# A change to a kernel

A Trainium2 kernel in Tile for eight cores. Each change is traced through the code before it is run; then its result is given, and at the end why.

## The inputs

From the reference program:

~~~python
D_MODEL = 1024
BATCH = 1
SEQ = 256
DEPTH = 1
DEC_BATCH = 1
DEC_SEQ = 2048
PAST_LEN = 256
GRID_W = 64
N_HEADS_A = 8
HEAD_DIM = 64
W_A = N_HEADS_A * HEAD_DIM
W_B = 512
CONV_K = 31
CONV_PAD = CONV_K // 2
WIN_R_MAX = 8
WIN_C = 16
EPS = 1e-6
PROJ_SPLITS = (W_A, 2 * W_A, 3 * W_A, 4 * W_A, 4 * W_A + 2 * W_B, 4 * W_A + 3 * W_B)
D_IN = 4 * W_A + 3 * W_B + 2 * D_MODEL
kernel_name = "gated_natten_conformer_prefix_diffusion"
_drawn_inputs = setup_float32
def setup_float32(seed: int = 0) -> dict:
    key = jax.random.key(0)
    ks = jax.random.split(key, 20)
    n = jax.random.normal
    f32 = jnp.float32
    return {
        "x_prompt": n(ks[0], (BATCH, SEQ, D_MODEL), f32),
        "x_sample": n(ks[1], (DEC_BATCH, DEC_SEQ, D_MODEL), f32),
        "cache_k": n(ks[2], (DEC_BATCH, DEPTH, PAST_LEN, N_HEADS_A, HEAD_DIM), f32),
        "cache_v": n(ks[3], (DEC_BATCH, DEPTH, PAST_LEN, N_HEADS_A, HEAD_DIM), f32),
        "c": n(ks[4], (DEC_BATCH, D_MODEL), f32),
        "c_ctx": n(ks[5], (D_MODEL,), f32),
        "rms_g": 1.0 + 0.1 * n(ks[6], (DEPTH, D_MODEL), f32),
        "w_ada": 0.5 * D_MODEL ** -0.5 * n(ks[7], (DEPTH, D_MODEL, 3 * D_MODEL), f32),
        "b_ada": 0.01 * n(ks[8], (DEPTH, 3 * D_MODEL), f32),
        "w_in": D_MODEL ** -0.5 * n(ks[9], (DEPTH, D_MODEL, D_IN), f32),
        "b_in": 0.01 * n(ks[10], (DEPTH, D_IN), f32),
        "rel_bias": 0.1 * n(ks[11], (DEPTH, N_HEADS_A, 2 * WIN_R_MAX - 1, 2 * WIN_C - 1), f32),
        "dw_w": CONV_K ** -0.5 * n(ks[12], (DEPTH, CONV_K, W_B), f32),
        "dw_b": 0.01 * n(ks[13], (DEPTH, W_B), f32),
        "ln_g": 1.0 + 0.1 * n(ks[14], (DEPTH, W_B), f32),
        "ln_b": 0.01 * n(ks[15], (DEPTH, W_B), f32),
        "w_proj_a": W_A ** -0.5 * n(ks[16], (DEPTH, W_A, D_MODEL), f32),
        "w_proj_b": W_B ** -0.5 * n(ks[17], (DEPTH, W_B, D_MODEL), f32),
        "w_out": D_MODEL ** -0.5 * n(ks[18], (DEPTH, D_MODEL, D_MODEL), f32),
        "final_g": 1.0 + 0.1 * n(ks[19], (D_MODEL,), f32),
    }
def setup_float32(seed=0):
    import zlib
    import numpy as np
    out = dict(_drawn_inputs(seed))
    spreads = {}
    factors = {'cache_k': 8.0,
     'cache_v': 7.398,
     'b_ada': 4.474,
     'b_in': 6.309,
     'rel_bias': 64.0,
     'dw_b': 8.0,
     'ln_g': 7.644,
     'ln_b': 64.0}
    for name, (base, spread) in spreads.items():
        noise = np.random.default_rng([zlib.crc32(name.encode()), seed]).standard_normal(out[name].shape)
        drawn = base * np.exp(spread * noise) if base else spread * noise
        out[name] = __import__('jax').numpy.asarray(drawn.astype(out[name].dtype))
    for name, factor in factors.items():
        out[name] = (out[name] * factor).astype(out[name].dtype)
    return out
def setup_inputs():
    return {k: jnp.asarray(v).astype(jnp.bfloat16) for k, v in setup_float32(0).items()}
~~~

## The kernel

This version passes the check below. Parts that the changes do not touch are left out, as marked.

~~~python
import concourse.bass as bass
import concourse.tile as tile
from concourse import mybir
from concourse.expressions_rust import smax, smin
from concourse.replica_groups import get_cc_xor_peer_info
BF = mybir.dt.bfloat16
F32 = mybir.dt.float32
I32 = mybir.dt.int32
AF = mybir.ActivationFunctionType
OP = mybir.AluOpType
AX = mybir.AxisListType
ALL = ("core_a", "core_b", "hbm")
GROUPS = [list(range(8))]
NEG = -1.0e30
EPS = 1e-6
KW = (0, 8, 24, 32)
def input_shard_spec():
    return {
        "w_ada": (None, None, ALL),
        "b_ada": (None, ALL),
        "rel_bias": (None, ALL, None, None),
        "cache_k": (None, None, None, ALL, None),
        "cache_v": (None, None, None, ALL, None),
    }
def kernel(tc, ins, outs):
    from contextlib import ExitStack
    with ExitStack() as ctx:
        _body(ctx, tc, ins, outs)
def _body(ctx, tc, ins, outs):
    nc = tc.nc
    V, S, P, T = nc.vector, nc.scalar, nc.gpsimd, nc.tensor
    ET = mybir.EngineType
    one = ctx.enter_context(tc.sbuf_pool(name="one", bufs=1))
    wp = ctx.enter_context(tc.sbuf_pool(name="wp", bufs=7))
    wk = ctx.enter_context(tc.sbuf_pool(name="wk", bufs=2))
    ps = ctx.enter_context(tc.psum_pool(name="ps", bufs=2))
    SYNC = mybir.DependencyInfo(mybir.DependencyClass.Sync, mybir.DependencyReason.DATA)
    def after(inst, dep):
        tc.add_manual_dep(inst.ins, dep.ins.name, SYNC, reason="bus order")
    def st(shape, dt, name, tag=None):
        return one.tile(shape, dt, name=name, tag=tag or name)
    def mm_ps(name="mmps"):
        return ps.tile([128, 512], F32, name=name, tag="mm", bufs=2)
    def s_ps(shape, dt, name="sps"):
        return ps.tile(shape, dt, name=name, tag="s", bufs=2)
    def pt_ps(shape, dt, name="ptps"):
        return ps.tile(shape, dt, name=name, tag="pt", bufs=1)
    def o_ps(shape, dt, name="ops"):
        return ps.tile(shape, dt, name=name, tag="o", bufs=1)
# ... lines 50 to 54 left out
    def wchunk(c0, name, dep=None):
        t = wp.tile([128, 8, 512], BF, name=name, tag="w")
        d = nc.sync.dma_start(out=t[:], in_=w_in_v[:, :, c0:c0 + 512])
        if dep is not None:
            after(d, dep)
        return t
# ... lines 61 to 68 left out
    S.dma_start(out=rows[8:16, :], in_=ins["c_ctx"][:].rearrange("(k p) -> k p", p=128))
    P.dma_start(out=rows[16:19, :], in_=ins["b_ada"][0].rearrange("(k p) -> k p", p=128))
    P.dma_start(out=rows[19:27, :], in_=ins["rms_g"][0].rearrange("(k p) -> k p", p=128))
# ... lines 72 to 75 left out
    P.affine_select(out=ident[:], in_=ident[:], compare_op=OP.not_equal, fill=1.0, base=0,
                    pattern=[[-1, 128]], channel_multiplier=1)
# ... lines 78 to 84 left out
    wz = wk.tile([128, 1536], BF, name="wz", tag="sb", bufs=2)
    V.memset(wz[:, 0:640], 0.0)
    VC = st([128, 2, 65], BF, "VC")
# ... lines 88 to 91 left out
    xs = st([128, 2, 1024], BF, "xs")
    for i in range(2):
        nc.sync.dma_start(out=xs[:, i, :], in_=xs_in[bass.ds(pid * 256 + 128 * i, 128), :])
    w_v = wp.tile([128, 8, 512], BF, name="w_v", tag="w")
# ... lines 96 to 98 left out
    tpad = nc.dram_tensor("tpad", [872], BF)
    P.dma_start(out=tpad[264:729].unsqueeze(0), in_=ins["rel_bias"][0, 0].rearrange("a b -> (a b)").unsqueeze(0))
    P.dma_start(out=tpad[0:264].unsqueeze(0), in_=zrow[:, 0:264])
    P.dma_start(out=tpad[729:872].unsqueeze(0), in_=zrow[:, 0:143])
    L = st([128, 640], BF, "L")
    nh = st([128, 3], F32, "nh")
# ... lines 105 to 119 left out
    S.dma_start(out=rows[27:35, :].rearrange("k (a p) -> k a p", a=2),
                in_=b_in[0:1024].rearrange("(a k p) -> k a p", a=2, p=64))
    S.dma_start(out=rows[35:71, :], in_=b_in[1024:5632].rearrange("(k p) -> k p", p=128))
# ... lines 123 to 126 left out
    def heat(n):
        ph = mm_ps("ph")
        for _ in range(n):
            T.matmul(ph[:], lhsT=wz[:, 0:128], rhs=wz[:, 128:640], start=True, stop=True)
# ... lines 131 to 142 left out
    inc = cc.remote_dma_broadcast_einops(modall[:], modm[:].rearrange("p a b -> p (a b)"),
                                         remote_sem=cc.sems[0], repeat="R p f -> S p R f")
    cc.wait_inc(cc.sems[0], inc, acquire=[modall[:]])
    modcc.__exit__(None, None, None)
    heat(9)
    after(nc.sync.dma_start(out=w_v[:, 4:8, :], in_=w_in_v[:, 4:8, 1024:1536]), i_mod)
# ... lines 149 to 161 left out
    def junk_t():
        return wk.tile([128, 1024], BF, name="junk", tag="pr", bufs=2)
# ... lines 164 to 179 left out
    pxs = [ps.tile([128, 2, 512], BF, name="px", tag="mm", bufs=2), ps.tile([128, 1, 512], BF, name="px", tag="mm", bufs=2),
# ... lines 181 to 192 left out
    P.affine_select(out=flip[:], in_=flip[:], compare_op=OP.not_equal, fill=1.0, base=-127,
                    pattern=[[1, 128]], channel_multiplier=1)
    P.affine_select(out=repm[:], in_=repm[:], compare_op=OP.not_equal, fill=1.0, base=0,
                    pattern=[[0, 8], [-1, 16]], channel_multiplier=1)
    P.affine_select(out=cm[:, 0], in_=cm[:, 0], compare_op=OP.is_ge, fill=NEG, base=8,
                    pattern=[[1, 32]], channel_multiplier=-1)
    P.affine_select(out=cm[:, 0, 16:32], in_=cm[:, 0, 16:32], compare_op=OP.is_ge, fill=NEG, base=7 - 16,
                    pattern=[[-1, 16]], channel_multiplier=1)
    P.affine_select(out=cm[:, 1], in_=cm[:, 1], compare_op=OP.is_ge, fill=NEG, base=0,
                    pattern=[[1, 32]], channel_multiplier=-1)
    P.affine_select(out=cm[:, 1], in_=cm[:, 1], compare_op=OP.is_ge, fill=NEG, base=15,
                    pattern=[[-1, 32]], channel_multiplier=1)
    P.affine_select(out=cm[:, 2, 0:16], in_=cm[:, 2, 0:16], compare_op=OP.is_ge, fill=NEG, base=-8,
                    pattern=[[1, 16]], channel_multiplier=-1)
    P.affine_select(out=cm[:, 2], in_=cm[:, 2], compare_op=OP.is_ge, fill=NEG, base=23,
                    pattern=[[-1, 32]], channel_multiplier=1)
    for rt, lo, n, base, step, cmul in ((0, 0, 16, 15, 16, -1), (0, 0, 16, 112, -16, 1),
                                        (1, 0, 16, 15, 16, -1), (1, 12, 4, 112, -16, 1),
                                        (2, 4, 4, 15 - 64, 16, -1), (2, 0, 16, 176, -16, 1)):
        P.affine_select(out=rm[:, rt, lo:lo + n], in_=rm[:, rt, lo:lo + n], compare_op=OP.is_ge, fill=NEG,
                        base=base + step * lo, pattern=[[step, n]], channel_multiplier=cmul)
    bias = st([128, 3, 3, 768], BF, "bias", "bias")
# ... lines 215 to 228 left out
    def bias_flip(ct, off, D, rts):
        pb = s_ps([128, 512], F32, "pb")
        u0 = off + 1 + 31 * (D + 1)
        view = bass.AP(Lr.tensor, Lr.offset + u0, [list(Lr.ap[0]), [31, 16], [1, 32]])
        T.matmul(pb[:], lhsT=flip[:], rhs=view, start=True, stop=True)
        for rt in rts:
            j0 = 0 if rt == 0 else 4
            dst = bias[:, rt, ct, 32 * j0:512]
            V.tensor_tensor(dst, pb[:, 32 * j0:512], dst, OP.add)
    def mask(ct):
        for rt in range(3):
            j0 = 0 if rt == 0 else 4
            P.tensor_tensor(bias[:, rt, ct, 32 * j0:512].rearrange("p (a b) -> p a b", b=32),
                            rm[:, rt, j0:16].unsqueeze(2).to_broadcast([128, 16 - j0, 32]),
                            cmr[:, ct, :].unsqueeze(1).to_broadcast([128, 16 - j0, 32]), OP.add)
# ... lines 244 to 284 left out
    RQK = st([128, 8, 288], BF, "RQK")
    RV = st([64, 8, 288], BF, "RV")
    VV = st([64, 8, 288], BF, "VV", "tb")
    QK = st([128, 8, 288], BF, "QK", "ta")
    KC = st([128, 256], BF, "KC")
# ... lines 290 to 294 left out
    def natural(dst, src):
        return ((dst[:, 0:256].rearrange("p (r i c) -> p i r c", r=4, i=2),
                 src[:, 32:288].rearrange("p (i r c) -> p i r c", i=2, r=4)),
                (dst[:, 256:288], src[:, 0:32]))
# ... lines 299 to 314 left out
    VW = st([128, 34, 65], BF, "VW", "tv")
    P.memset(VW[:, :, 64:65], 1.0)
    B4 = st([128, 4, 32], F32, "B4")
    P.tensor_copy(B4[:], I4[:].unsqueeze(1).to_broadcast([128, 4, 32]))
    identP = st([128, 2, 64], BF, "identP")
# ... lines 320 to 333 left out
    for h in range(8):
# ... lines 335 to 359 left out
        if 2 <= h:
            bias_flip(*flips[h - 2])
    cc.wait_inc(cc.sems[1], iv, acquire=[RV[:]])
    VA = st([64, 34, 128], BF, "VA", "tg")
    VAw = VA[:, 0:32, :].rearrange("p (s w) (r c) -> p w s r c", w=4, c=32)
# ... lines 365 to 368 left out
    iq = cc.remote_dma_broadcast_einops(RQK[:], QK[:], remote_sem=cc.sems[0], rearrange="R p S f -> S p R f")
    cc.wait_inc(cc.sems[0], iq, acquire=[RQK[:]])
    a2a.__exit__(None, None, None)
    Klo = st([64, 8, 288], BF, "Klo", "tc")
# ... lines 373 to 381 left out
    def proj(wt, m):
        p = mm_ps()
        for k in range(8):
            T.matmul(p[:, 0:288], lhsT=wt[:, k, 128 * m:128 * m + 128], rhs=hT[:, k, :],
                     start=(k == 0), stop=(k == 7))
        return p
    def glu_b(ct):
        p = proj(w_gb, ct)
        S.activation(tg[:, ct, :], p[:, 0:288], AF.Tanh, bias=hbgb[:, ct:ct + 1], scale=0.5)
    def glu_a(ct):
# ... lines 392 to 403 left out
        for dst, lo in ((smin(pid + 1, 7), (256, 318)), (smax(pid - 1, 0), (15, 301))):
            slot = hs[:, bass.ds(dst, 1), :].rearrange("p o (a f) -> p (o a) f", a=4)
            for e in range(2):
                P.tensor_copy(slot[:, :, 15 * e:15 * e + 15], ue[:, :, lo[e]:lo[e] + 15])
        n = c.remote_dma_broadcast_einops(hr[:], hs[:], remote_sem=c.sems[0], rearrange="R p S f -> S p R f")
        c.wait_inc(c.sems[0], n, acquire=[hr[:]])
        hx.__exit__(None, None, None)
    def halo():
        for src, lo, m in ((smax(pid - 1, 0), (0, 286), 0), (smin(pid + 1, 7), (271, 333), 1)):
            slot = hr[:, bass.ds(src, 1), :].rearrange("p o (a f) -> p (o a) f", a=4)
            for e in range(2):
                P.tensor_scalar(ue[:, :, lo[e]:lo[e] + 15], slot[:, :, 15 * e:15 * e + 15], mk[:, m:m + 1], None, OP.mult)
        for s in range(4):
            for gq in range(4):
                nc.sync.dma_start(out=U4[32 * s:32 * s + 32, :, gq, :], in_=ue[32 * gq:32 * gq + 32, :, s:s + 348])
        late_loads()
    late = {}
    def late_loads():
        wg[1] = wchunk(3584 + 512, "w_g1")
        late["wpb"] = wpb = wp.tile([128, 4, 1024], BF, name="wpb", tag="w")
        nc.sync.dma_start(out=wpb[:], in_=ins["w_proj_b"][0].rearrange("(k p) n -> p k n", p=128))
        late["fg"] = fg = st([128, 512], BF, "fg")
        for j in range(2):
            nc.sync.dma_start(out=fg[64 * j:64 * j + 64, :],
                              in_=ins["final_g"][512 * j:512 * j + 512].partition_broadcast(64))
        late["fgp"] = fgp = st([128, 256], BF, "fgp")
        late["xp2"] = xp2 = st([128, 256], BF, "xp2")
        for j in range(4):
            nc.sync.dma_start(out=fgp[32 * j:32 * j + 32, :],
                              in_=ins["final_g"][256 * j:256 * j + 256].partition_broadcast(32))
            nc.sync.dma_start(out=xp2[32 * j:32 * j + 32, :], in_=xp_in[bass.ds(pid * 32, 32), 256 * j:256 * j + 256])
        wo_v = ins["w_out"][0].rearrange("(k p) n -> p k n", p=128)
        late["wo"] = wo = []
        for i in range(2):
            t = wp.tile([128, 4, 1024], BF, name="wo%d" % i, tag="w")
            nc.sync.dma_start(out=t[:], in_=wo_v[:, 4 * i:4 * i + 4, :])
            wo.append(t)
        late["wpa"] = wpa = wp.tile([128, 4, 1024], BF, name="wpa", tag="w")
        nc.sync.dma_start(out=wpa[:], in_=ins["w_proj_a"][0].rearrange("(k p) n -> p k n", p=128))
    szb = st([128, 4, 288], BF, "szb")
    sza = st([64, 8, 288], BF, "sza")
    def silu_col(wt, m, bcols, hb, out):
        p = proj(wt, m)
        h = wk.tile([128, 288], BF, name="zh", tag="zh", bufs=2)
        V.tensor_scalar(h[:], p[:, 0:288], bcols[:, m:m + 1], 0.5, OP.add, OP.mult)
        t = wk.tile([128, 288], BF, name="zt", tag="zt", bufs=2)
        S.activation(t[:], h[:], AF.Tanh)
        if out is szb:
            V.scalar_tensor_tensor(out[:, m, :], t[:], 1.0, h[:], OP.add, OP.mult)
        else:
            for e in range(2):
                V.scalar_tensor_tensor(out[:, 2 * m + e, :], t[64 * e:64 * e + 64], 1.0, h[64 * e:64 * e + 64],
                                       OP.add, OP.mult)
    cv = {}
    def conv(ct):
        if ct == 0:
            cv["uc"] = st([128, 4, 288], BF, "uc", "t1a")
        uc = cv["uc"]
        p = mm_ps()
        for step in range(8):
            for gq in range(4):
                T.matmul(p[32 * gq:32 * gq + 32, 0:318], lhsT=W4[:, 8 * (4 * ct + gq) + step, :],
                         rhs=U4[:, ct, gq, 4 * step:4 * step + 318], start=(step == 0), stop=(step == 7),
                         skip_group_check=True)
        V.tensor_scalar(uc[:, ct, 32:288].rearrange("p (i r c) -> p i r c", i=2, r=4),
                        p[:, 0:256].rearrange("p (r i c) -> p i r c", r=4, i=2), dwb[:, ct:ct + 1], None, OP.add)
        V.tensor_scalar(uc[:, ct, 0:32], p[:, 286:318], dwb[:, ct:ct + 1], None, OP.add)
    def ln_mean():
        uc = cv["uc"]
        pm = mm_ps()
        for ct in range(4):
            T.matmul(pm[:, 0:288], lhsT=ones[:], rhs=uc[:, ct, :], start=(ct == 0), stop=(ct == 3))
        cv["dc"] = dc = st([128, 4, 288], BF, "dc", "t1b")
        V.tensor_tensor(dc[:], uc[:], pm[:, 0:288].unsqueeze(1).to_broadcast([128, 4, 288]), OP.subtract)
        cv["dq"] = dq = st([128, 4, 288], BF, "dq", "t1c")
        S.activation(dq[:], dc[:], AF.Square)
    yb = st([128, 4, 288], BF, "yb")
    vs = st([128, 3], F32, "vs")
    V.memset(vs[:], 1.0)
    vhi = st([128, 2, 3], BF, "vhi")
    toks = ((0, 128), (128, 256), (160, 288))
    def ln_var():
        dq = cv["dq"]
        pvv = mm_ps()
        for i, (lo, hi) in enumerate(toks):
            for ct in range(4):
                T.matmul(pvv[0:hi - lo, i:i + 1], lhsT=dq[:, ct, lo:hi], rhs=ones[:, 0:1], start=(ct == 0),
                         stop=(ct == 3), skip_group_check=True)
        V.tensor_scalar(vs[:], pvv[:, 0:3], EPS, None, OP.add)
        P.tensor_tensor(vs[:], vs[:], nh[:], OP.pow)
        P.tensor_copy(vhi[:, 0, :], vs[:])
        P.tensor_tensor(vhi[:, 1, :], vs[:], vhi[:, 0, :], OP.subtract)
    def ln_out():
        dc = cv["dc"]
        pr = mm_ps()
        for i, (lo, hi) in enumerate(((0, 128), (128, 160), (160, 288))):
            n = hi - lo
            for e in range(2):
                T.matmul(pr[:, lo:hi], lhsT=vhi[0:n, e, i:i + 1].to_broadcast([n, 128]), rhs=ident[0:n, 0:n],
                         start=(e == 0), stop=(e == 1))
        tn = st([128, 4, 288], BF, "tn", "t1c")
        V.tensor_tensor(tn[:], dc[:], pr[:, 0:288].unsqueeze(1).to_broadcast([128, 4, 288]), OP.mult)
        cv["vh"] = vh = st([128, 4, 288], BF, "vh", "t1a")
        for ct in range(4):
            V.tensor_scalar(vh[:, ct, :], tn[:, ct, :], hlng[:, ct:ct + 1], hlnb[:, ct:ct + 1], OP.mult, OP.add)
    def ln_act():
        vh = cv["vh"]
        cv["tv"] = tv = st([128, 4, 288], BF, "tv", "t1b")
        S.activation(tv[:], vh[:], AF.Tanh)
        V.tensor_tensor(vh[:], vh[:], szb[:], OP.mult)
    def ln_fin():
        V.scalar_tensor_tensor(yb[:], cv["tv"][:], 1.0, cv["vh"][:], OP.add, OP.mult)
    def gate(j):
        if j == 8:
            cv["tgt"] = st([128, 16, 288], BF, "tgt", "tg")
        p = proj(wg[j // 4], j % 4)
        S.activation(cv["tgt"][:, j, :], p[:, 0:288], AF.Tanh, bias=hbg[:, j:j + 1], scale=0.5)
    segs = ((0, 160), (160, 288))
    def proj_b(sg, o0, no):
        if sg == 0 and o0 == 0:
            cv["m2"] = st([128, 8, 288], BF, "m2")
        lo, hi = segs[sg]
        n = hi - lo
        p = mm_ps()
        for i in range(no):
            for k in range(4):
                T.matmul(p[:, n * i:n * i + n], lhsT=late["wpb"][:, k, 128 * (o0 + i):128 * (o0 + i) + 128],
                         rhs=yb[:, k, lo:hi], start=(k == 0), stop=(k == 3))
        V.scalar_tensor_tensor(cv["m2"][:, o0:o0 + no, lo:hi], cv["tgt"][:, 8 + o0:8 + o0 + no, lo:hi], 1.0,
                               p[:, 0:n * no].rearrange("p (a b) -> p a b", b=n), OP.add, OP.mult)
    gs = st([128, 1024], BF, "gs")
    gp = st([128, 256], F32, "gp")
    def gate_rows(hf):
        pg = mm_ps()
        if hf < 2:
            for kk in range(4):
                T.matmul(pg[:, 128 * kk:128 * kk + 128], lhsT=ghb[:, 4 * hf + kk, 0:1].to_broadcast([128, 128]),
                         rhs=ident[:], start=True, stop=True)
            S.copy(gs[:, 512 * hf:512 * hf + 512], pg[:])
        else:
            for j in range(4):
                for e in range(2):
                    T.matmul(pg[32 * j:32 * j + 32, 128 * e:128 * e + 128],
                             lhsT=ghb[:, 2 * j + e, 1:2].to_broadcast([128, 32]), rhs=ident[:], start=True, stop=True,
                             skip_group_check=True)
            S.copy(gp[:], pg[:, 0:256])
    wos = {}
    def scale_wout():
        wos["t"] = t = st([128, 8, 1024], BF, "wos", "tu")
        for k in range(8):
            P.tensor_tensor(t[:, k, :], late["wo"][k // 4][:, k % 4, :], gs[:], OP.mult)
    kvp = st([32, 1024], BF, "kvp")
    def kv_rows():
        psk = pt_ps([32, 512], BF, "psk")
        for h in range(8):
            T.transpose(psk[:, 64 * h:64 * h + 64], QK[64:128, h, 256:288], ident[64:128, 64:128])
        S.copy(kvp[:, 0:512], psk[:])
        psv = o_ps([32, 512], BF, "psv")
        for h in range(8):
            T.transpose(psv[:, 64 * h:64 * h + 64], VV[:, h, 256:288], ident[0:64, 0:64])
        V.tensor_copy(kvp[:, 512:1024], psv[:])
    zb = [lambda m=m: silu_col(w_zb, m, bzb, hvec[:, 24:28], szb) for m in range(4)]
    za = [lambda m=m: silu_col(w_za, m, bza, hvec[:, 12:16], sza) for m in range(4)]
    gates = [lambda j=j: gate(j) for j in range(16)]
    grow = [lambda hf=hf: gate_rows(hf) for hf in range(3)]
    cvs = [lambda ct=ct: conv(ct) for ct in range(4)]
    for ct in range(4):
        fillers += [(15, lambda ct=ct: glu_b(ct)), (15, lambda ct=ct: glu_a(ct))]
    fillers += [(12, gates[8]), (0, halo), (5, grow[0]), (12, gates[9]), (12, zb[0]), (5, grow[1]), (12, zb[1]), (2, grow[2]),
                (12, zb[2]), (12, zb[3]), (12, za[0]), (12, za[1]), (12, gates[10])]
# ... lines 574 to 580 left out
    def fill(n=1):
        for _ in range(n):
            if fillers:
                fillers.pop()[1]()
    QP = st([64, 8, 32], BF, "QP")
    V.tensor_copy(QP[:], RQK[0:64, :, 256:288])
    KP = st([64, 8, 32], BF, "KP")
    V.tensor_copy(KP[:], RQK[64:128, :, 256:288])
    V.tensor_copy(Klo[:, :, 0:256], RQK[64:128, :, 0:256])
    QT = st([128, 4, 256], BF, "QT")
    for w in range(4):
        for half in range(2):
            src = RQK[0:64, 4 * half:4 * half + 4, 0:256].rearrange("p s (r c) -> p s r c", c=64)[:, :, :, 16 * w:16 * w + 16]
            dst = QT[64 * half:64 * half + 64, w, 0:256].rearrange("p (s r c) -> p s r c", s=4, r=4)
            if half == 0:
                P.tensor_copy(dst, src)
            else:
                V.tensor_copy(dst, src)
    P.tensor_tensor(W4[:], I4[:].unsqueeze(1).to_broadcast([128, 128, 32]),
# ... lines 600 to 603 left out
    for q in range(3):
        n = 16 if q < 2 else 2
        pvw = pt_ps([128, 16, 64], BF, "pvw")
        for i in range(n):
            T.transpose(pvw[:, i, :], VA[:, 16 * q + i, :], ident[0:64, 0:64])
        if q == 1:
            S.copy(VW[:, 16 * q:16 * q + n, 0:64], pvw[:, 0:n, :])
        else:
            V.tensor_copy(VW[:, 16 * q:16 * q + n, 0:64], pvw[:, 0:n, :])
        fill(1)
    OT = st([64, 2304], BF, "OT", "ta")
    OTs = [OT[:, 0:1280].rearrange("p (a f) -> p a f", a=8), OT[:, 1280:2304].rearrange("p (a f) -> p a f", a=8)]
    ROs = [st([64, 8, 160], BF, "RO0"), st([64, 8, 128], BF, "RO1")]
    tiles = [("p", 0), ("p", 1)]
    for w in range(4):
# ... lines 619 to 622 left out
    def stage_s(pair):
        seqs, post = [], []
        for i in (2 * pair, 2 * pair + 1):
            b, w = tiles[i]
            sp = s_ps([128, 1024], F32, "sp")
            seq = []
            seqs.append(seq)
            if b == "p":
                seq.append((sp[:, 0:256], QP[:].rearrange("p a b -> p (a b)")[:, 128 * w:128 * w + 128],
                            KP[:].rearrange("p a b -> p (a b)")))
                post.append((i, sp, None))
                continue
            half = b // 2
            psl = slice(64 * half, 64 * half + 64)
            lhs = QT[psl, w, 128 * (b % 2):128 * (b % 2) + 128]
            kt = Klo[:] if half == 0 else RQK[64:128]
            if b == 0:
                s0, nb, c0 = 0, 3, 128
            elif b == 3:
                s0, nb, c0 = 5, 3, 128
            else:
                s0, nb, c0 = 2 * b - 1, 4, 0
            for j in range(nb):
                seq.append((sp[:, c0 + 128 * j:c0 + 128 * j + 128], lhs,
                            kt[:, s0 + j, 0:256].rearrange("p (r c) -> p r c", c=64)[:, :, KW[w]:KW[w] + 32]))
            seq.append((sp[:, 512:768], lhs, KC[psl, :]))
            post.append((i, sp, (s0, nb, c0)))
        for j in range(5):
            for seq in seqs:
                if j < len(seq):
                    T.matmul(seq[j][0], lhsT=seq[j][1], rhs=seq[j][2], start=True, stop=True)
        for i, sp, geo in post:
            b, w = tiles[i]
            pr = wk.tile([128, 768], BF, name="pr", tag="pr", bufs=2)
            nm = wk.tile([128, 1], F32, name="nm", tag="nm", bufs=3)
            if geo is None:
                V.tensor_reduce(nm[:], sp[:, 0:256], AX.X, OP.max, negate=True)
                S.activation(pr[:, 0:256], sp[:, 0:256], AF.Exp, bias=nm[:], scale=1.0)
                state[i] = (pr, [VW[:, 32, :], VW[:, 33, :]])
                continue
            s0, nb, c0 = geo
            rt = 1 if b == 0 else (2 if b == 3 else 0)
            cty = (0, 1, 1, 2)[w]
            sb = wk.tile([128, 768], F32, name="sb", tag="sb", bufs=2)
            V.tensor_tensor_reduce(sb[:, c0:768], sp[:, c0:768], bias[:, rt, cty, c0:768], -1.0, 3.0e38,
                                   OP.add, OP.min, nm[:])
            S.activation(pr[:, 0:768 - c0], sb[:, c0:768], AF.Exp, bias=nm[:], scale=-1.0)
            state[i] = (pr, [VW[:, 4 * (s0 + j) + w, :] for j in range(nb)] + [VC[:, 0, :], VC[:, 1, :]])
    def stage_t(i):
        pr, vb = state[i]
        nb = len(vb)
        ptp = pt_ps([128, 768], BF, "ptp") if i % 2 == 0 else ps.tile([128, 768], BF, name="ptp", tag="mm", bufs=2)
        for j in range(nb):
            T.transpose(ptp[:, 128 * j:128 * j + 128], pr[:, 128 * j:128 * j + 128], ident[:])
        pT = wk.tile([128, 768], BF, name="pT", tag="pT", bufs=2)
        if i % 2:
            V.tensor_copy(pT[:, 0:128 * nb], ptp[:, 0:128 * nb])
        else:
            S.copy(pT[:, 0:128 * nb], ptp[:, 0:128 * nb])
        state[i] = (pT, vb)
    pos = {}
    def stage_v(i):
        pT, vb = state[i]
        nb = len(vb)
        if i % 2 == 0:
            pos[i // 2] = ps.tile([128, 2, 128], F32, name="po", tag="o", bufs=1)
# ... lines 689 to 691 left out
        if i % 2:
            rc = wk.tile([128, 2], F32, name="rc", tag="rc", bufs=3)
            V.reciprocal(rc[:], po[:, :, 64])
            on = ons[i // 2] = wk.tile([128, 2, 64], BF, name="on", tag="on", bufs=2)
            V.tensor_tensor(on[:], po[:, :, 0:64], rc[:].unsqueeze(2).to_broadcast([128, 2, 64]), OP.mult)
    def stage_o(i):
        on = ons[i // 2]
        pot = ps.tile([128, 128], BF, name="pot", tag="o", bufs=1)
        T.transpose(pot[:], on[:].rearrange("p a b -> p (a b)"), ident[:])
        for e in range(2):
            b, w = tiles[i - 1 + e]
            src = pot[64 * e:64 * e + 64, :]
            if b == "p":
                src = src.rearrange("p (a b) -> p a b", a=4)
                dst = OTs[0][:, 4 * w:4 * w + 4, 0:32]
            else:
                src = src.rearrange("p (s r c) -> p s r c", s=2, r=4)
                o0 = 0 if w // 2 else 32
                dst = OTs[w // 2][:, 2 * b:2 * b + 2, o0:o0 + 128]
                dst = dst.rearrange("p s (r c) -> p s r c", c=32)[:, :, :, 16 * (w % 2):16 * (w % 2) + 16]
            S.copy(dst, src)
    n_p = len(tiles) // 2
    n_h = 4
    ya = st([128, 4, 288], BF, "ya", "szb")
    sze = sza[:].rearrange("p (m e) f -> p m e f", e=2)
    def gated(sg):
        lo, hi = segs[sg]
        ROe = ROs[sg][:].rearrange("p (m e) f -> p m e f", e=2)
        for e in range(2):
            V.tensor_tensor(ya[64 * e:64 * e + 64, :, lo:hi], ROe[:, :, e, :], sze[:, :, e, lo:hi], OP.mult)
    def proj_c(c, mid):
        lo = 32 + 64 * c
        p = mm_ps()
        for o in range(8):
            for k in range(4):
                T.matmul(p[:, 64 * o:64 * o + 64], lhsT=late["wpa"][:, k, 128 * o:128 * o + 128],
                         rhs=ya[:, k, lo:lo + 64], start=(k == 0), stop=(k == 3))
            if o == 3 and mid:
                mid()
        m1 = wk.tile([128, 512], BF, name="m1", tag="m1", bufs=2)
        m1v = m1[:].rearrange("p (a b) -> p a b", b=64)
        V.scalar_tensor_tensor(m1v, cv["tgt"][:, 0:8, lo:lo + 64], 1.0,
                               p[:].rearrange("p (a b) -> p a b", b=64), OP.add, OP.mult)
        V.tensor_tensor(cv["mT"][:, :, lo:lo + 64], m1v, cv["m2"][:, :, lo:lo + 64], OP.add)
    def proj_a(sg, o0, no, mid=None):
        if sg == 0 and o0 == 0:
            cv["mT"] = st([128, 8, 288], BF, "mT", "tw")
        lo, hi = segs[sg]
        n = hi - lo
        p = mm_ps()
        for i in range(no):
            for k in range(4):
                T.matmul(p[:, n * i:n * i + n], lhsT=late["wpa"][:, k, 128 * (o0 + i):128 * (o0 + i) + 128],
                         rhs=ya[:, k, lo:hi], start=(k == 0), stop=(k == 3))
            if mid and i == no // 2 - 1:
                mid()
        m1 = wk.tile([128, 512], BF, name="m1", tag="m1", bufs=2)
        m1v = m1[:, 0:n * no].rearrange("p (a b) -> p a b", b=n)
        V.scalar_tensor_tensor(m1v, cv["tgt"][:, o0:o0 + no, lo:hi], 1.0,
                               p[:, 0:n * no].rearrange("p (a b) -> p a b", b=n), OP.add, OP.mult)
        V.tensor_tensor(cv["mT"][:, o0:o0 + no, lo:hi], m1v, cv["m2"][:, o0:o0 + no, lo:hi], OP.add)
    acc = {}
    def res_in(c, pz):
        acc[c] = pz
        sel = identP[:, c // 2, :]
        for j in range(2):
            T.matmul(pz[64 * j:64 * j + 64, :], lhsT=sel, rhs=xs[:, c % 2, 512 * j:512 * j + 512],
                     start=True, stop=False, skip_group_check=True)
    def chunk_mm(c, ks):
        pz = acc[c]
        for k in ks:
            for j in range(2):
                T.matmul(pz[64 * j:64 * j + 64, :], lhsT=cv["mT"][:, k, 32 + 64 * c:96 + 64 * c],
                         rhs=wos["t"][:, k, 512 * j:512 * j + 512], start=False, stop=(k == 7), skip_group_check=True)
    def chunk_sq(c):
        s2 = acc["s", c] = wk.tile([128, 1], F32, name="s2", tag="s2", bufs=2)
        S.activation(junk_t()[:, 0:512], acc[c][:], AF.Square, accum_out=s2[:])
    def chunk_norm(c):
        psr = mm_ps("psr") if c != 1 else s_ps([128, 512], F32, "psr")
        T.matmul(psr[:, 0:1], lhsT=B2[:].rearrange("p a b -> p (a b)"), rhs=acc["s", c][:], start=True, stop=True)
        acc["r", c] = r2 = wk.tile([128, 1], F32, name="r2", tag="r2", bufs=2)
        V.tensor_scalar(r2[:], psr[:, 0:1], 1.0 / 1024, EPS, OP.mult, OP.add)
        P.tensor_tensor(r2[:], r2[:], nh[:, 0:1], OP.pow)
        acc["f", c] = zf = wk.tile([128, 512], F32, name="zf", tag="sb", bufs=2)
        V.tensor_tensor(zf[:], acc[c][:], late["fg"][:], OP.mult)
    def chunk_out(c):
        acc["y", c] = eys[c][:, 0, :]
        V.tensor_scalar(acc["y", c], acc["f", c][:], acc["r", c][:], None, OP.mult)
    def prompt_mm():
        pp = mm_ps()
        for k in range(8):
            for j in range(4):
                T.matmul(pp[32 * j:32 * j + 32, 0:256], lhsT=cv["mT"][:, k, 0:32],
                         rhs=late["wo"][k // 4][:, k % 4, 256 * j:256 * j + 256],
                         start=(k == 0), stop=(k == 7), skip_group_check=True)
        acc["p"] = pp
    def prompt_norm():
        pp = acc["p"]
        zp = acc["zp"] = st([128, 256], F32, "zp")
        V.tensor_tensor(zp[:], pp[:, 0:256], gp[:], OP.mult)
        V.tensor_tensor(zp[:], zp[:], late["xp2"][:], OP.add)
        ssp = st([128, 1], F32, "ssp")
        S.activation(junk_t()[:, 0:256], zp[:], AF.Square, accum_out=ssp[:])
        acc["ssp"] = ssp
    def prompt_rms():
        ssp = acc["ssp"]
        psp = mm_ps("psp")
        T.matmul(psp[:, 0:1], lhsT=B4[:].rearrange("p a b -> p (a b)"), rhs=ssp[:], start=True, stop=True)
        msp = st([128, 1], F32, "msp")
        V.tensor_scalar(msp[:], psp[:, 0:1], 1.0 / 1024, EPS, OP.mult, OP.add)
        rsp = st([128, 1], F32, "rsp")
        P.tensor_tensor(rsp[:], msp[:], nh[:, 0:1], OP.pow)
        acc["rsp"] = rsp
    def prompt_out():
        zp, rsp = acc["zp"], acc["rsp"]
        V.scalar_tensor_tensor(eyp[:, 0, :], zp[:], rsp[:], late["fgp"][:], OP.mult, OP.mult)
    sent = {}
    def gather(cc, sends, local=None, last=None):
        for arm in tc.SwitchCoreId([ET.Pool]):
            r = arm.logical % 8
            if r:
                peer = get_cc_xor_peer_info(arm.logical, r, node_id_4=arm.node_id_4)
                for sem, dst, src, buf in sends:
                    cc.remote_dma(dst(r), src, remote_sem=cc.sems[sem], pid=peer.peer_pid,
                                  local_sem=None if local is None else cc.sems[local],
                                  routing_id=peer.peer_routing_id, dma_engine_mask=peer.peer_dma_mask)
                if local is not None:
                    n = bin(peer.peer_dma_mask).count("1") * len(sends)
                    key = (arm.node_id_4, arm.logical)
                    sent[key] = sent.get(key, 0) + n
                if last:
                    cc.wait_inc(cc.sems[local], sent[key], acquire_for_writing=last, block_collective=True)
            else:
                inc = sum(bin(get_cc_xor_peer_info(arm.logical + q, q, node_id_4=arm.node_id_4).peer_dma_mask).count("1")
                          for q in range(1, 8))
                for sem, dst, src, buf in sends:
                    cc.wait_inc(cc.sems[sem], inc, acquire=[buf])
    def send_chunk(c):
        y, ey = acc["y", c], eys[c]
        gather(cB, [(3 + 2 * c + j, lambda r, j=j: ey[64 * j:64 * j + 64, r, :], y[64 * j:64 * j + 64, :],
                     ey[64 * j:64 * j + 64, 1:8, :]) for j in range(2)], local=2,
               last=[e[:, 0, :] for e in eys] + [eyp[:, 0, :]] if c == 3 else None)
    spid = nc.sync.partition_id()
    def put_kv():
        with tc.If(spid == 0):
            for t, o in ((0, outs[2]), (1, outs[3])):
                ov = o[0, 0].rearrange("(b q) h d -> q b (h d)", q=128)
                fsl = slice(512 * t, 512 * t + 512)
                nc.sync.dma_start(out=ov[0:32, 0, :], in_=kvp[:, fsl])
                nc.sync.dma_start(out=ov[32:128, 0, :], in_=lnds["kv"][32:128, 0, fsl])
                nc.sync.dma_start(out=ov[:, 1, :], in_=lnds["kv"][:, 1, fsl])
    def put_prompt():
        with tc.If(spid == 0):
            for j in range(4):
                fsl = slice(256 * j, 256 * j + 256)
                nc.sync.dma_start(out=outs[0][0, :, fsl].rearrange("(r p) f -> p r f", p=32),
                                  in_=eyp[32 * j:32 * j + 32, :, :])
    outv = outs[1][0].rearrange("(r h a i t) f -> i h a t r f", h=2, a=2, i=2, t=32)
    def put_chunk(c):
        ey = eys[c]
        with tc.If(spid == 0):
            for j in range(2):
                psl, fsl = slice(64 * j, 64 * j + 64), slice(512 * j, 512 * j + 512)
                for a in range(2):
                    nc.sync.dma_start(out=outv[c // 2, c % 2, a, :, :, fsl],
                                      in_=ey[64 * j + 32 * a:64 * j + 32 * a + 32, :, :])
    stage_s(0)
    fill(2)
    def pair(q, f):
        a, b = 2 * q, 2 * q + 1
        stage_t(a)
        f[0]()
        if q:
            stage_o(a - 1)
            if q - 1 == n_h:
                send_ro(0)
        stage_t(b)
        f[4]()
        if q + 1 < n_p:
            stage_s(q + 1)
        f[1]()
        stage_v(a)
        stage_v(b)
        f[2]()
        f[3]()
    def nop():
        pass
    lnds = {}
    def send_ro(i):
        lnds["t"] = lnd = wp.tile([128, 2, 2048], BF, name="lnd", tag="w")
        lnds["kv"] = kvl = lnd[:, 0, :].rearrange("p (a f) -> p a f", a=2)
        blk = tc.collective(replica_groups=GROUPS, shared_outs=[ROs[0][:], lnd[:]], sems=2)
        c = blk.__enter__()
        n = c.remote_dma_broadcast_einops(ROs[0][:], OTs[0], remote_sem=c.sems[0], rearrange="R p S f -> S p R f")
        c.wait_inc(c.sems[0], n, acquire=[ROs[0][:]])
        gather(c, [(1, lambda r: kvl[32 * (r % 4):32 * (r % 4) + 32, r // 4, :], kvp[:], kvl)])
        put_kv()
        blk.__exit__(None, None, None)
    for q in range(n_h + 1):
        left = 4 * (n_h + 1 - q)
        def f(left=left):
            goal = sum(w for w, _ in fillers) / state_left["n"]
            state_left["n"] -= 1
            got = 0
            while fillers and got + fillers[-1][0] / 2 <= goal:
                got += fillers[-1][0]
                fill()
        if q == 0:
            state_left = {"n": left}
        pair(q, [f] * 4 + [nop])
    fill(99)
    pb0 = [lambda o=o: proj_b(0, o[0], o[1]) for o in ((0, 3), (3, 3), (6, 2))]
    pa0 = [lambda o=o: proj_a(0, o[0], o[1]) for o in ((0, 3), (3, 3), (6, 2))]
    def more(n):
        def f():
            for _ in range(n):
                later.pop()()
        return f
    pair(5, [more(2), more(2), pb0[0], pb0[1], nop])
    pb0[2]()
    gated(0)
    pair(6, [more(2), more(2), nop, nop, nop])
    pa0[0]()
    pa0[1]()
    pair(7, [nop, lambda: proj_b(1, 0, 4), lambda: proj_b(1, 4, 4), nop, nop])
    stage_t(2 * n_p - 2)
    lnd = lnds["t"]
    eyp = lnd[:, 1, :].rearrange("p (a f) -> p a f", a=8)
    eys = [wp.tile([128, 8, 512], BF, name="ey%d" % c, tag="w") for c in range(3)]
    eys.append(st([128, 8, 512], BF, "ey3", "bias"))
    blkB = tc.collective(replica_groups=GROUPS, shared_outs=[ROs[1][:], eyp[:, 1:8, :]] + [e[:, 1:8, :] for e in eys], sems=11)
    cB = blkB.__enter__()
    pa0[2]()
    stage_o(2 * n_p - 3)
    stage_t(2 * n_p - 1)
    res_in(0, s_ps([128, 512], F32, "pz"))
    stage_v(2 * n_p - 2)
    stage_v(2 * n_p - 1)
    man.__exit__(None, None, None)
    man = tc.manual_schedule()
    man.__enter__()
    prompt_mm()
    stage_o(2 * n_p - 1)
    n1 = cB.remote_dma_broadcast_einops(ROs[1][:], OTs[1], remote_sem=cB.sems[0], rearrange="R p S f -> S p R f")
    cB.wait_inc(cB.sems[0], n1, acquire=[ROs[1][:]])
    prompt_norm()
    chunk_mm(0, range(6))
    prompt_rms()
    prompt_out()
    gather(cB, [(1, lambda r: eyp[:, r, :], eyp[:, 0, :], eyp[:, 1:8, :])], local=2)
    put_prompt()
    chunk_mm(0, range(6, 8))
    chunk_sq(0)
    res_in(1, s_ps([128, 512], F32, "pz"))
    chunk_mm(1, range(3))
    gated(1)
    chunk_norm(0)
    chunk_mm(1, range(3, 6))
    chunk_out(0)
    send_chunk(0)
    put_chunk(0)
    proj_c(2, None)
    chunk_mm(1, range(6, 8))
    chunk_sq(1)
    res_in(2, pt_ps([128, 512], F32, "pz"))
    res_in(3, o_ps([128, 512], F32, "pz"))
    proj_c(3, lambda: chunk_norm(1))
    chunk_out(1)
    send_chunk(1)
    put_chunk(1)
    chunk_mm(2, range(8))
    chunk_sq(2)
    chunk_mm(3, range(3))
    for c in (2, 3):
        chunk_norm(c)
        chunk_out(c)
        send_chunk(c)
        if c == 2:
            chunk_mm(3, range(3, 8))
            chunk_sq(3)
        put_chunk(c)
    blkB.__exit__(None, None, None)
    man.__exit__(None, None, None)
~~~

## The check

Each version is built for the chip and then run in the instruction-level simulator with its race detector on. The run must end, and the outputs must be finite and agree with the reference within bounds. A version can fail by a data race, a semaphore race, a deadlock, NaN or inf, wrong values, a read of memory that it has not written, or a refusal by the build. The simulator fills memory that was never written with NaN and refuses most reads of bytes that still belong to an earlier tile. Tile gives a tile its slot at its first write; tiles of one tag take their slots in the order in which the code first writes them, while other ready work may be reordered; a deadlock over slots is found when the kernel is built.

## Change 1, to the kernel above

~~~diff
--- before.py
+++ after.py
@@ -719,7 +719,18 @@
         ROe = ROs[sg][:].rearrange("p (m e) f -> p m e f", e=2)
         for e in range(2):
             V.tensor_tensor(ya[64 * e:64 * e + 64, :, lo:hi], ROe[:, :, e, :], sze[:, :, e, lo:hi], OP.mult)
-    def proj_c(c, mid):
+    def proj_bc(c, mid):
+        lo = 32 + 64 * c
+        p = mm_ps()
+        for o in range(8):
+            for k in range(4):
+                T.matmul(p[:, 64 * o:64 * o + 64], lhsT=late["wpb"][:, k, 128 * o:128 * o + 128],
+                         rhs=yb[:, k, lo:lo + 64], start=(k == 0), stop=(k == 3))
+            if o == 3 and mid:
+                mid()
+        V.scalar_tensor_tensor(cv["m2"][:, :, lo:lo + 64], cv["tgt"][:, 8:16, lo:lo + 64], 1.0,
+                               p[:].rearrange("p (a b) -> p a b", b=64), OP.add, OP.mult)
+    def proj_c(c, mid, mid2=None):
         lo = 32 + 64 * c
         p = mm_ps()
         for o in range(8):
@@ -732,6 +743,8 @@
         m1v = m1[:].rearrange("p (a b) -> p a b", b=64)
         V.scalar_tensor_tensor(m1v, cv["tgt"][:, 0:8, lo:lo + 64], 1.0,
                                p[:].rearrange("p (a b) -> p a b", b=64), OP.add, OP.mult)
+        if mid2:
+            mid2()
         V.tensor_tensor(cv["mT"][:, :, lo:lo + 64], m1v, cv["m2"][:, :, lo:lo + 64], OP.add)
     def proj_a(sg, o0, no, mid=None):
         if sg == 0 and o0 == 0:
@@ -777,6 +790,36 @@
     def chunk_out(c):
         acc["y", c] = eys[c][:, 0, :]
         V.tensor_scalar(acc["y", c], acc["f", c][:], acc["r", c][:], None, OP.mult)
+    def piece_in(q, pz):
+        acc["q", q] = pz
+        sel = identP[:, 1, 32 * q:32 * q + 32]
+        for j in range(4):
+            T.matmul(pz[32 * j:32 * j + 32, 0:256], lhsT=sel, rhs=xs[:, 1, 256 * j:256 * j + 256],
+                     start=True, stop=False, skip_group_check=True)
+    def piece_mm(q, ks):
+        pz = acc["q", q]
+        for k in ks:
+            for j in range(4):
+                T.matmul(pz[32 * j:32 * j + 32, 0:256], lhsT=cv["mT"][:, k, 224 + 32 * q:256 + 32 * q],
+                         rhs=wos["t"][:, k, 256 * j:256 * j + 256], start=False, stop=(k == 7), skip_group_check=True)
+    def piece_sq(q):
+        s2 = acc["qs", q] = wk.tile([128, 1], F32, name="s2", tag="s2", bufs=2)
+        S.activation(junk_t()[:, 0:256], acc["q", q][:, 0:256], AF.Square, accum_out=s2[:])
+    def piece_norm(q):
+        psr = mm_ps("psr")
+        T.matmul(psr[:, 0:1], lhsT=B4[:].rearrange("p a b -> p (a b)"), rhs=acc["qs", q][:], start=True, stop=True)
+        acc["qr", q] = r2 = wk.tile([128, 1], F32, name="r2", tag="r2", bufs=2)
+        V.tensor_scalar(r2[:], psr[:, 0:1], 1.0 / 1024, EPS, OP.mult, OP.add)
+        P.tensor_tensor(r2[:], r2[:], nh[:, 0:1], OP.pow)
+        acc["qf", q] = zf = wk.tile([128, 512], F32, name="zf", tag="sb", bufs=2)
+        V.tensor_tensor(zf[:, 0:256], acc["q", q][:, 0:256], late["fgp"][:], OP.mult)
+    def piece_out(q):
+        y = eqs[q]
+        V.tensor_scalar(y[:, 0, :], acc["qf", q][:, 0:256], acc["qr", q][:], None, OP.mult)
+    def piece_send(q):
+        y = eqs[q]
+        gather(cB, [(9 + q, lambda r: y[:, r, :], y[:, 0, :], y[:, 1:8, :])], local=2,
+               last=[e[:, 0, :] for e in eys + eqs] + [eyp[:, 0, :]] if q == 1 else None)
     def prompt_mm():
         pp = mm_ps()
         for k in range(8):
@@ -829,8 +872,7 @@
     def send_chunk(c):
         y, ey = acc["y", c], eys[c]
         gather(cB, [(3 + 2 * c + j, lambda r, j=j: ey[64 * j:64 * j + 64, r, :], y[64 * j:64 * j + 64, :],
-                     ey[64 * j:64 * j + 64, 1:8, :]) for j in range(2)], local=2,
-               last=[e[:, 0, :] for e in eys] + [eyp[:, 0, :]] if c == 3 else None)
+                     ey[64 * j:64 * j + 64, 1:8, :]) for j in range(2)], local=2)
     spid = nc.sync.partition_id()
     def put_kv():
         with tc.If(spid == 0):
@@ -840,21 +882,24 @@
                 nc.sync.dma_start(out=ov[0:32, 0, :], in_=kvp[:, fsl])
                 nc.sync.dma_start(out=ov[32:128, 0, :], in_=lnds["kv"][32:128, 0, fsl])
                 nc.sync.dma_start(out=ov[:, 1, :], in_=lnds["kv"][:, 1, fsl])
-    def put_prompt():
+    outv = outs[1][0].rearrange("(r h a i t) f -> i h a t r f", h=2, a=2, i=2, t=32)
+    def put_all():
         with tc.If(spid == 0):
+            for c in range(3):
+                ey = eys[c]
+                for j in range(2):
+                    fsl = slice(512 * j, 512 * j + 512)
+                    for a in range(2):
+                        nc.sync.dma_start(out=outv[c // 2, c % 2, a, :, :, fsl],
+                                          in_=ey[64 * j + 32 * a:64 * j + 32 * a + 32, :, :])
             for j in range(4):
                 fsl = slice(256 * j, 256 * j + 256)
                 nc.sync.dma_start(out=outs[0][0, :, fsl].rearrange("(r p) f -> p r f", p=32),
                                   in_=eyp[32 * j:32 * j + 32, :, :])
-    outv = outs[1][0].rearrange("(r h a i t) f -> i h a t r f", h=2, a=2, i=2, t=32)
-    def put_chunk(c):
-        ey = eys[c]
-        with tc.If(spid == 0):
-            for j in range(2):
-                psl, fsl = slice(64 * j, 64 * j + 64), slice(512 * j, 512 * j + 512)
-                for a in range(2):
-                    nc.sync.dma_start(out=outv[c // 2, c % 2, a, :, :, fsl],
-                                      in_=ey[64 * j + 32 * a:64 * j + 32 * a + 32, :, :])
+            for q in range(2):
+                for j in range(4):
+                    nc.sync.dma_start(out=outv[1, 1, q, :, :, 256 * j:256 * j + 256],
+                                      in_=eqs[q][32 * j:32 * j + 32, :, :])
     stage_s(0)
     fill(2)
     def pair(q, f):
@@ -913,13 +958,15 @@
     pair(6, [more(2), more(2), nop, nop, nop])
     pa0[0]()
     pa0[1]()
-    pair(7, [nop, lambda: proj_b(1, 0, 4), lambda: proj_b(1, 4, 4), nop, nop])
+    pair(7, [nop, lambda: proj_bc(2, None), nop, nop, nop])
     stage_t(2 * n_p - 2)
     lnd = lnds["t"]
     eyp = lnd[:, 1, :].rearrange("p (a f) -> p a f", a=8)
-    eys = [wp.tile([128, 8, 512], BF, name="ey%d" % c, tag="w") for c in range(3)]
-    eys.append(st([128, 8, 512], BF, "ey3", "bias"))
-    blkB = tc.collective(replica_groups=GROUPS, shared_outs=[ROs[1][:], eyp[:, 1:8, :]] + [e[:, 1:8, :] for e in eys], sems=11)
+    eys = [wp.tile([128, 8, 512], BF, name="ey%d" % c, tag="w") for c in range(2)]
+    eyq = st([128, 6144], BF, "eyq", "bias")
+    eys.append(eyq[:, 0:4096].rearrange("p (a f) -> p a f", a=8))
+    eqs = [eyq[:, 4096:6144].rearrange("p (a f) -> p a f", a=8), st([128, 8, 256], BF, "eq1", "RQK")[:]]
+    blkB = tc.collective(replica_groups=GROUPS, shared_outs=[ROs[1][:], eyp[:, 1:8, :]] + [e[:, 1:8, :] for e in eys + eqs], sems=11)
     cB = blkB.__enter__()
     pa0[2]()
     stage_o(2 * n_p - 3)
@@ -930,45 +977,53 @@
     man.__exit__(None, None, None)
     man = tc.manual_schedule()
     man.__enter__()
-    prompt_mm()
+    chunk_mm(0, range(4))
     stage_o(2 * n_p - 1)
     n1 = cB.remote_dma_broadcast_einops(ROs[1][:], OTs[1], remote_sem=cB.sems[0], rearrange="R p S f -> S p R f")
     cB.wait_inc(cB.sems[0], n1, acquire=[ROs[1][:]])
+    chunk_mm(0, range(4, 8))
+    chunk_sq(0)
+    res_in(1, s_ps([128, 512], F32, "pz"))
+    chunk_mm(1, range(4))
+    chunk_norm(0)
+    chunk_out(0)
+    send_chunk(0)
+    chunk_mm(1, range(4, 8))
+    chunk_sq(1)
+    gated(1)
+    def finish(c):
+        chunk_norm(c)
+        chunk_out(c)
+        send_chunk(c)
+    def between():
+        finish(1)
+        proj_c(2, None)
+    proj_bc(3, between)
+    res_in(2, pt_ps([128, 512], F32, "pz"))
+    piece_in(0, o_ps([128, 512], F32, "pz"))
+    chunk_mm(2, range(8))
+    chunk_sq(2)
+    def out2():
+        chunk_out(2)
+        send_chunk(2)
+    proj_c(3, lambda: chunk_norm(2), out2)
+    piece_in(1, s_ps([128, 512], F32, "pz"))
+    prompt_mm()
     prompt_norm()
-    chunk_mm(0, range(6))
+    piece_mm(0, range(8))
+    piece_sq(0)
     prompt_rms()
     prompt_out()
     gather(cB, [(1, lambda r: eyp[:, r, :], eyp[:, 0, :], eyp[:, 1:8, :])], local=2)
-    put_prompt()
-    chunk_mm(0, range(6, 8))
-    chunk_sq(0)
-    res_in(1, s_ps([128, 512], F32, "pz"))
-    chunk_mm(1, range(3))
-    gated(1)
-    chunk_norm(0)
-    chunk_mm(1, range(3, 6))
-    chunk_out(0)
-    send_chunk(0)
-    put_chunk(0)
-    proj_c(2, None)
-    chunk_mm(1, range(6, 8))
-    chunk_sq(1)
-    res_in(2, pt_ps([128, 512], F32, "pz"))
-    res_in(3, o_ps([128, 512], F32, "pz"))
-    proj_c(3, lambda: chunk_norm(1))
-    chunk_out(1)
-    send_chunk(1)
-    put_chunk(1)
-    chunk_mm(2, range(8))
-    chunk_sq(2)
-    chunk_mm(3, range(3))
-    for c in (2, 3):
-        chunk_norm(c)
-        chunk_out(c)
-        send_chunk(c)
-        if c == 2:
-            chunk_mm(3, range(3, 8))
-            chunk_sq(3)
-        put_chunk(c)
+    piece_mm(1, range(3))
+    piece_norm(0)
+    piece_out(0)
+    piece_send(0)
+    piece_mm(1, range(3, 8))
+    piece_sq(1)
+    piece_norm(1)
+    piece_out(1)
+    piece_send(1)
+    put_all()
     blkB.__exit__(None, None, None)
     man.__exit__(None, None, None)
~~~

### Trace

1. Hunks in order.
- `proj_bc` is new: one `mm` bank, reads `wpb`, `yb` and `tgt[8:16]`, writes 64 columns of `m2`. `proj_c` gains `mid2`.
- `piece_in`/`piece_mm`/`piece_sq`/`piece_norm`/`piece_out`/`piece_send` are new. They use tags `s2`, `r2`, `sb`, `pr` and `mm`, and semaphores 9 and 10.
- `send_chunk` loses `last`.
- `put_all` replaces `put_prompt` and `put_chunk`.
- Pair 7 calls `proj_bc(2, None)`.
- `eys` is two `w` tiles plus a view of `eyq` (tag `bias`). `eqs` is a view of `eyq` plus `eq1` (tag `RQK`).
- The tail is reordered.

2. Semaphores. `sems=11` gives 0..10. RO1 uses 0, the prompt 1, local completions 2, and `3 + 2 * c + j` for c=0..2 gives 3..8. `9 + q` gives 9 and 10. Apart from 2, no index is shared between sends. On core 0 each is waited once for the sum of seven mask counts, one send per peer per semaphore, which matches `inc`.

3. Local count on semaphore 2. Each `gather` adds mask bits × `len(sends)`: 2+2+2 for the chunks, 1 for the prompt, 1+1 for the pieces, 9 sends per peer in all. The only wait is at `q == 1`, which is the last gather in the code, so `sent[key]` is the full total. The conditional parses as `(list + list) if q == 1 else None`. The list holds slot 0 of three `eys`, two `eqs` and `eyp`, so every source is covered.

4. `w` slots, 7. Can `wpb`, now read in `proj_bc(3)` after `ey0` and `ey1` are written, overfill the tag? The tiles still live at that point are wpb, wo0, wo1, wpa, lnd, ey0 and ey1: seven. The old tail held wo0, wo1, wpa, lnd, ey0, ey1 and ey2, with `wpb` already free. The `ey` tile moved out pays for the longer life. `ey1` follows `w_g1` by seven tiles, and gates 0..7, needed by `pa0`, are issued before the block. No slot cycle.

5. Tag `bias`. `bias` is 3·3·768·2 = 13824 B and `eyq` is 12288 B, so it fits. The views are 0:4096 (8×512) and 4096:6144 (8×256), disjoint. The last reader of `bias` is the `tensor_tensor_reduce` of `stage_s(8)`, issued in pair 7 (`q + 1 < n_p`, with n_p = 9 inferred from the pair calls). `blkB` is opened afterwards.

6. Tag `RQK`. `st` sets the tag to the name, so `eq1` does share with `RQK`. Sizes are 4096 B against 4608 B. Readers of `RQK` are the QP, KP, Klo and QT copies and `kt = ... RQK[64:128]` in `stage_s`, the last again in pair 7. Could a peer write `eq1` on core 0 while a core 0 matmul still reads `RQK`? `eqs` slots 1:8 are in `shared_outs` of `blkB`, so the block's readiness depends on the slot, as `eyq` does. Both old readers precede it in code. The `a2a` block that wrote `RQK` has exited. Whether a left-out line uses this tag is not visible.

7. Token layout of the pieces. Column 32+128i+32r+t holds token 64r+32i+t. Chunk 3 is i=1 with rows from `xs[:, 1]`. Piece q takes columns 224+32q, which is r=2+q, and the selector is `identP[:, 1, 32q:32q+32]`, the half of chunk 3's 64-column selector with a=q. The output is `outv[1, 1, q, ...]` with shape [32, 8, 256], the shape of `eqs[q][32j:32j+32]`. The 256-wide feature block j matches `fgp` and `xs[:, 1, 256j:...]`. `B4` sums partitions equal mod 32, as the prompt needs too.

8. Accumulation. `piece_in` opens four groups in one bank with start=True, at partitions 32j. The Trainium skill's PSUM page says `first_mm` clears bits per bank and 32-partition quadrant. Each j owns one quadrant, so no group loses its bits. `piece_mm` then adds with start=False over k=0..7, on columns 0:256 that `piece_in` has set.

9. PSUM tags. `s` (2 slots): pz0, pz1, psr(1), piece 1. psr(1) needs pz0 released, which follows the `zf` multiply of `chunk_norm(0)`, earlier in code. Piece 1 needs pz1 or psr(1), both read by `chunk_norm(1)` inside `between`. `pt`: pz2 after `stage_t(16)`. `o`: piece 0 after the `pot` of `stage_o(17)`, which S.copy has drained.

10. `mm` (2 slots), nested case. `proj_bc(3)` holds p. At o=3 `finish(1)` uses `s`, not `mm`, and `proj_c(2)` takes the second slot and releases it by its own `scalar_tensor_tensor`. Three live tiles never occur. In `proj_c(3)`, p plus psr(2) makes two. `prompt_mm` needs the slot of p or psr(2), both read by then. psp and both piece psr tiles follow one at a time. Interleaved matmuls go to different banks, and each four-k group is finished before the call to `mid`.

11. Data order of `m2` and `mT`. `m2` is created by `proj_b(0,0,3)` in pair 5. Columns 160:224 come from `proj_bc(2)` in pair 7, before `proj_c(2)` reads them. Columns 224:288 come from `proj_bc(3)`, whose VectorE write follows `between`, and are read first by `proj_c(3)`. `mT` 0:160 is complete after `pa0[2]`, issued before `chunk_mm(0, range(4))`. Chunk 2 follows `proj_c(2)`; the pieces follow `proj_c(3)`. `gated(1)` precedes both `proj_c` calls and follows the RO1 wait.

12. Work tiles with two buffers. `s2`: c=0,1,2,q0,q1, each read by its norm matmul before the second next is written. `zf` on `sb`: zf(2) is consumed in `out2`, before piece 0's. `r2` likewise. The `m1` of `proj_c(3)` stays live across `out2`, and no other `m1` is made there.

13. Cross-core waits. All cores issue the order chunk 0, 1, 2, prompt, piece 0, piece 1. Core 0's Pool blocks at each receive, but no peer needs anything from core 0 once its RO1 broadcast is out, and that was issued earlier. No cycle.

14. `put_all`. It reads slots 1:8 after the Pool waits with `acquire=[buf]` for every send, and slot 0 after the VectorE writes. It covers chunks 0..2, the prompt and both pieces, so all rows of chunk 3 are stored. It lies inside the block, as the removed stores did.

15. Operands. `piece_norm` reads one PSUM input plus SBUF `fgp`. The Pool `pow` works on SBUF only. `piece_out` writes bf16 to SBUF. PE output partitions start at 0/32/64/96. AP indexing on `eys[2]` and `eqs` is three-dimensional and valid, as `eyp` shows.

16. Weighing: no suspicion survived. The riskiest new access is the peers' write to `eq1` over `RQK`, closed by `shared_outs=... for e in eys + eqs` after pair 7's last `stage_s`. Next is the full `w` tag, closed by `for c in range(2)`. The forecast is that it passes, with the remaining doubt on left-out uses of tags.

Verdict before the run: it passes the check (chance of passing: 85 in 100).

### Result

The version passed the check.

## Why change 1 passed

A near version deadlocked:

~~~text
concourse.bass_interp.DeadlockException: Deadlock detected!
Tile ey1_2518 (needed by I-2521, InstRemoteDMABroadcastHostgenTriggerAnt from kernel.py::969) is waiting for a slot of tag 'w' of pool 'wp' (bufs=7); only 6 of that tag's slots are held (by ey0_2517, lnd_1653, wo0_972, wo1_974, wpa_976, wpb_957).
If the tiles on a line above must be live at the same time, raise bufs= for their tag or give some of them another tag.
Core 0, ins I-2522, InstRegisterAlu from kernel.py::969 deadlocked waiting for instruction I-2521, InstRemoteDMABroadcastHostgenTriggerAnt from kernel.py::969 to start in instruction I-2522
[cut]
~~~

From that version to this one:

~~~diff
--- before.py
+++ after.py
@@ -963,7 +963,8 @@
     lnd = lnds["t"]
     eyp = lnd[:, 1, :].rearrange("p (a f) -> p a f", a=8)
-    eys = [wp.tile([128, 8, 512], BF, name="ey%d" % c, tag="w") for c in range(3)]
-    eq = st([128, 2, 8, 256], BF, "eq", "bias")
-    eqs = [eq[:, q] for q in range(2)]
+    eys = [wp.tile([128, 8, 512], BF, name="ey%d" % c, tag="w") for c in range(2)]
+    eyq = st([128, 6144], BF, "eyq", "bias")
+    eys.append(eyq[:, 0:4096].rearrange("p (a f) -> p a f", a=8))
+    eqs = [eyq[:, 4096:6144].rearrange("p (a f) -> p a f", a=8), st([128, 8, 256], BF, "eq1", "RQK")[:]]
     blkB = tc.collective(replica_groups=GROUPS, shared_outs=[ROs[1][:], eyp[:, 1:8, :]] + [e[:, 1:8, :] for e in eys + eqs], sems=11)
     cB = blkB.__enter__()
~~~

The easiest place to break was tag `w` of pool `wp`, with `bufs=7`. `proj_bc(3, between)` now reads `late["wpb"]` after `blkB` opens and after the `ROs[1]` broadcast; in the old code the last `wpb` read was `proj_b(1, 4, 4)` in pair 7.

Live together are `wpb`, `wo0`, `wo1`, `wpa`, `lnd`, `ey0`, `ey1`: seven tiles for seven slots. What keeps it right is `for c in range(2)`, with the third landing buffer taken from `eyq` on tag `bias`.

The near version said `for c in range(3)`, so eight tiles were needed. Its message names `ey1`, needed by I-2521, a remote DMA broadcast trigger, and lists six holders, `wpb_957` among them. It places I-2521 at line 969, and by the diff header that line of the near version is `cB = blkB.__enter__()`. The trigger therefore belongs to the opening of the collective, before the `ROs[1]` broadcast. The opening needs the landing buffers in `shared_outs`, while `wpb` is released only by matmuls that the code places later. The message does not say why the seventh slot was not given to `ey1`.

The rule comes from the message: tiles of one tag that must be live together need as many slots. The other buffers fit: `eyq` takes 12288 of 13824 bytes, `eq1` 4096 of 4608, and the last printed readers of `bias` and `RQK` are in `stage_s(8)`, called in pair 7.

On a chip. No chip run of this version is shown, and a pass in the simulator leaves that open.

The trace in hindsight. The forecast was right. Step 4 decided it: seven live `w` tiles, with "The `ey` tile moved out pays for the longer life".

Step 13 is false in "Core 0's Pool blocks at each receive". Those `cc.wait_inc` calls lack `block_collective=True`, so they execute nothing and hold no engine. Step 14 is false in "after the Pool waits with `acquire=[buf]`": there is no Pool wait at these receives, and the sync stores in `put_all`, as readers of the acquired buffers, wait for the counts.

Step 2 is too wide in "On core 0 each is waited once": that holds for semaphore 1 and 3..10, while semaphore 0 is announced on every core with `n1`, and semaphore 2 only on the sending cores.

Step 4's account of gates 0..7 rested on the left-out lines that queue them, and step 6 left open other uses of tag `RQK`. The pass settles both doubts for the build and simulator. Step 16 ranked `eq1` above the `w` tag, but the near run failed on `w`.

To carry over. When a change moves a weight tile's last read past the opening of a collective, count all tiles of its tag live there, including the landing buffers in `shared_outs`, against `bufs`.
